# A change to a kernel

A Trainium2 kernel in raw Bass for eight cores. Each change is traced through the code before it is run; then its result is given, and at the end why.

## The inputs

From the reference program:

~~~python
D_MODEL = 1024
BATCH = 2
SEQ = 8192
DEPTH = 1
GRID_W = 64
CTX_LEN = 256
HEAD_DIM = 64
N_Q_HEADS = 8
N_KV_HEADS = 2
GQA_GROUP = N_Q_HEADS // N_KV_HEADS
WINDOW = 128
BLOCK = 128
ROPE_BASE = 10000.0
ROPE_PAIRS = HEAD_DIM // 4
N_GMLP_GROUPS = 8
GMLP_GROUP_DIM = 64
GMLP_WIDTH = N_GMLP_GROUPS * GMLP_GROUP_DIM
CHUNK = 128
FFN_HIDDEN = ((8 * D_MODEL // 3 + 255) // 256) * 256
Q_W = N_Q_HEADS * HEAD_DIM
KV_W = N_KV_HEADS * HEAD_DIM
IN_SPLITS = (Q_W, Q_W + KV_W, Q_W + 2 * KV_W, Q_W + 2 * KV_W + GMLP_WIDTH,
             Q_W + 2 * KV_W + 2 * GMLP_WIDTH, Q_W + 2 * KV_W + 2 * GMLP_WIDTH + D_MODEL)
IN_W = Q_W + 2 * KV_W + 2 * GMLP_WIDTH + 2 * D_MODEL
LN_EPS = 1e-5
NEG_INF = -1e30
DEEPNORM_ALPHA = (2 * DEPTH) ** 0.25
DEEPNORM_BETA = (8 * DEPTH) ** -0.25
kernel_name = 'hybrid_window_gqa_gmlp_dit_block'
def setup_inputs(seed: int = 0) -> dict:
    key = jax.random.key(seed)
    ks = jax.random.split(key, 21)
    f32 = jnp.float32
    def nrm(k, shape, s):
        return jax.random.normal(k, shape, f32) * s
    return {
        'x': nrm(ks[0], (BATCH, SEQ, D_MODEL), 1.0),
        'c': nrm(ks[1], (BATCH, D_MODEL), 1.0),
        'ctx': nrm(ks[2], (BATCH, CTX_LEN, D_MODEL), 1.0),
        'c_ctx': nrm(ks[3], (D_MODEL,), 1.0),
        'w_ada': nrm(ks[4], (DEPTH, D_MODEL, 6 * D_MODEL), 0.5 * D_MODEL ** -0.5),
        'b_ada': nrm(ks[5], (DEPTH, 6 * D_MODEL), 0.02),
        'w_in': nrm(ks[6], (DEPTH, D_MODEL, IN_W), D_MODEL ** -0.5),
        'attn_sink': nrm(ks[7], (DEPTH, N_Q_HEADS), 0.5),
        'gmlp_ln_g': 1.0 + nrm(ks[8], (DEPTH, GMLP_WIDTH), 0.02),
        'gmlp_ln_b': nrm(ks[9], (DEPTH, GMLP_WIDTH), 0.02),
        'w_spatial': nrm(ks[10], (DEPTH, N_GMLP_GROUPS, CHUNK, CHUNK), CHUNK ** -0.5),
        'b_spatial': 1.0 + nrm(ks[11], (DEPTH, N_GMLP_GROUPS, CHUNK), 0.02),
        'w_branch_a': nrm(ks[12], (DEPTH, Q_W, D_MODEL), Q_W ** -0.5),
        'w_branch_b': nrm(ks[13], (DEPTH, GMLP_WIDTH, D_MODEL), GMLP_WIDTH ** -0.5),
        'w_out': nrm(ks[14], (DEPTH, D_MODEL, D_MODEL), DEEPNORM_BETA * D_MODEL ** -0.5),
        'ln1_g': 1.0 + nrm(ks[15], (DEPTH, D_MODEL), 0.02),
        'ln1_b': nrm(ks[16], (DEPTH, D_MODEL), 0.02),
        'w_ffn_in': nrm(ks[17], (DEPTH, D_MODEL, 2 * FFN_HIDDEN), D_MODEL ** -0.5),
        'w_ffn_out': nrm(ks[18], (DEPTH, FFN_HIDDEN, D_MODEL), DEEPNORM_BETA * FFN_HIDDEN ** -0.5),
        'ln2_g': 1.0 + nrm(ks[19], (DEPTH, D_MODEL), 0.02),
        'ln2_b': nrm(ks[20], (DEPTH, D_MODEL), 0.02),
    }
~~~

## The kernel

This version passes the check below. Parts that the changes do not touch are left out, as marked.

~~~python
import numpy as np
from contextlib import ExitStack
import concourse.bass as bass
import concourse.mybir as mybir
from concourse.bass_utils import run_bass_kernel_spmd
F32 = mybir.dt.float32
BF16 = mybir.dt.bfloat16
AF = mybir.ActivationFunctionType
ALU = mybir.AluOpType
NCORES = 8
D = 1024
T = 2048
NT = 16
NTG = 4
TH = 2304
CTX = 256
FFH = 2816
NR = 11
NEARLY = 7
ALPHA = 2.0 ** 0.25
EPS = 1e-5
SEQ = 8192
EXPSET = ('exp',)
GELUSET = ('gelu',)
SILUSET = ('silu',)
TANHSET = ('exp', 'gelu', 'silu')
class Tile:
    def __init__(self, spots):
        self.spots = spots
        self.spot = None
        self.givers = 0
        self.left = 0
        self.gave = []
def flat(ops):
    out = []
    stack = [ops]
    while stack:
        a = stack.pop()
        if a is None:
            continue
        if isinstance(a, Op):
            out.append(a)
        else:
            stack.extend(a)
    return out
class Op:
    def __init__(self, eng, prio, cost, fn, after, behind, takes, gives, tab, key, nbytes):
        self.eng, self.prio, self.cost, self.fn = eng, prio, cost, fn
        self.takes, self.gives, self.tab, self.key, self.nbytes = takes, gives, tab, key, nbytes
        self.after = flat(after)
        self.behind = flat(behind)
        self.next = []
        self.open = 0
        self.done = None
        self.tick = None
        self.num = 0
        self.swap = 4.0
class Plan:
    ENG = ('pe', 'act', 'dve', 'pool', 'sp')
    LAG = {'pe': 0.24, 'act': 0.10, 'dve': 0.10, 'pool': 1.2, 'sp': 0.1}
    SLACK = {'pe': 0.12, 'act': 0.15, 'dve': 0.15, 'pool': 0.2, 'sp': 0.05}
    def __init__(self):
        self.ops = []
        self.q = {e: [] for e in self.ENG}
        self.seq = []
    def op(self, eng, prio, cost, fn, after=(), behind=(), takes=(), gives=(), tab=None):
        o = Op(eng, prio, cost, fn, after, behind, list(takes), list(gives), tab, None, 0)
        for t in o.gives:
            t.givers += 1
        o.num = len(self.ops)
        self.ops.append(o)
        return o
    def dma(self, eng, prio, kb, fn, key, after=(), behind=(), takes=(), gives=()):
        o = Op(eng, prio, 0.06 if eng == 'sp' else 0.9, fn, after, behind, list(takes), list(gives), None, key, kb * 1024)
        for t in o.gives:
            t.givers += 1
        o.num = len(self.ops)
        self.ops.append(o)
        return o
    def arrange(self):
        unit_free = {}
        unit_of = {}
        now = {e: 0.0 for e in self.ENG}
        ready = {e: [] for e in self.ENG}
        table = [None]
        flights = {'pool': [], 'sp': []}
        def share(now_):
            at = {'pool': 0, 'sp': 0}
            rest = {e: flights[e][0][1].nbytes if flights[e] else 0 for e in flights}
            t = 0.0
            while any(at[e] < len(flights[e]) for e in flights):
                live = [e for e in flights if at[e] < len(flights[e]) and flights[e][at[e]][0] <= t]
                coming = [flights[e][at[e]][0] for e in flights if at[e] < len(flights[e]) and flights[e][at[e]][0] > t]
                if not live:
                    t = min(coming)
                    continue
                rate = 320e3 if len(live) == 1 else 150e3
                step = min([rest[e] / rate for e in live] + [c - t for c in coming])
                t += step
                for e in live:
                    rest[e] -= step * rate
                    if rest[e] < 1.0:
                        o = flights[e][at[e]][1]
                        if o.done is None or o.done > now_:
                            o.done = t + 1.2
                        at[e] += 1
                        rest[e] = flights[e][at[e]][1].nbytes if at[e] < len(flights[e]) else 0
        for o in self.ops:
            o.open = len(o.after) + len(o.behind)
            for a in o.after + o.behind:
                a.next.append(o)
            for t in o.takes:
                t.left = t.givers
        for o in self.ops:
            if o.open == 0:
                ready[o.eng].append(o)
        def spot_for(t, busy):
            best = None
            for s in t.spots:
                if any(unit_of.get(u) is not None or u in busy for u in s):
                    continue
                at = max([unit_free.get(u, (0.0, ()))[0] for u in s])
                if best is None or at < best[0]:
                    best = (at, s)
            return best
        def estimate(o):
            at = now[o.eng]
            for a in o.after:
                at = max(at, a.done + (0.02 if a.eng == o.eng and a.key is None and o.eng == 'pe' else self.LAG[a.eng] if a.key is None else 0.1))
            busy = set()
            spots = []
            for t in o.takes:
                b = spot_for(t, busy)
                if b is None:
                    return None
                at = max(at, b[0])
                busy.update(b[1])
                spots.append(b[1])
            return at, spots
        left = len(self.ops)
        while left:
            best = None
            for e in self.ENG:
                cand = []
                for o in ready[e]:
                    r = estimate(o)
                    if r is None:
                        continue
                    at, spots = r
                    if o.tab is not None and table[0] not in o.tab:
                        at += o.swap
                    cand.append((at, o, spots))
                if not cand:
                    continue
                lo = min(c[0] for c in cand) + self.SLACK[e]
                c = min((c for c in cand if c[0] <= lo), key=lambda c: (c[1].prio, c[1].num))
                if best is None or c[0] < best[0]:
                    best = c
            if best is None:
                raise RuntimeError('stuck')
            at, o, spots = best
            e = o.eng
            if o.tab is not None and table[0] not in o.tab:
                at += 1.3 - o.swap
                table[0] = o.tab[0]
            ready[e].remove(o)
            for t, s in zip(o.takes, spots):
                t.spot = s
                for u in s:
                    for g in unit_free.get(u, (0.0, ()))[1]:
                        if g not in o.after:
                            o.after.append(g)
                    unit_of[u] = t
            now[e] = at + o.cost
            if o.key is not None:
                flights[e].append((at + (3.8 if e == 'pool' else 1.8), o))
                share(at)
            else:
                o.done = at + o.cost
            o.start = at
            for t in o.gives:
                t.left -= 1
                t.gave.append(o)
                if t.left == 0:
                    when = max(g.done + (self.LAG[g.eng] if g.key is None else 0.1) for g in t.gave)
                    for u in t.spot:
                        unit_of[u] = None
                        unit_free[u] = (when, tuple(t.gave))
            self.q[e].append(o)
            self.seq.append(o)
            left -= 1
            for n in o.next:
                n.open -= 1
                if n.open == 0:
                    ready[n.eng].append(n)
        self.span = max(o.done for o in self.ops)
    def emit(self, nc, es):
        awaited = set()
        for e in self.ENG:
            for o in self.q[e]:
                for a in o.after:
                    awaited.add(a)
        count = {}
        for e in self.ENG:
            for o in self.q[e]:
                if o.key is not None:
                    k = 'd_' + (o.key if isinstance(o.key, str) else o.key())
                    count[k] = count.get(k, 0) + 16
                    o.tick = (k, count[k])
                elif o in awaited:
                    k = 's_' + e
                    count[k] = count.get(k, 0) + 1
                    o.tick = (k, count[k])
        sems = {k: es.enter_context(nc.semaphore(k)) for k in count}
        known = {e: {} for e in self.ENG}
        waits = {}
        for o in self.seq:
            k = known[o.eng]
            ws = []
            for a in sorted(o.after, key=lambda a: -a.done):
                if a.eng == o.eng == 'pe':
                    continue
# ... lines 223 to 239 left out
        for e in self.ENG:
            def body(engine, e=e):
                for o in self.q[e]:
                    for s, n in waits[o]:
                        engine.wait_ge(sems[s], n)
                    ins = o.fn(engine)
                    if o.tick is not None:
                        ins.then_inc(sems[o.tick[0]], 16 if o.key is not None else 1)
                if e == 'sp':
                    for k, n in sorted(final.items()):
                        engine.wait_ge(sems[k], n)
            reg[e](body)
def layout():
    L = {}
    at = 0
    def put(name, n):
        nonlocal at
        L[name] = at
        at += (n + 31) // 32 * 32
    put('ident', 256); put('identf', 512); put('masks', 1024)
    put('esink', 32); put('esk', 32); put('modc', 384); put('badac', 384); put('sc', 32); put('cvec', 64)
    put('epsv', 32); put('neghalf', 32)
    put('stt', 12 * 64); put('mv', 12 * 32); put('dens', 4 * 64)
    put('bsbc', 2048); put('wst', 2048)
    at = (at + 63) // 64 * 64
    put('h', 32768)
    put('qg', 32768)
    put('vn', 16384)
    put('kT', 4608); put('vaug', 4768); put('kcT', 512); put('vcaug', 544)
    put('pt', 10240); put('sbt', 4096); put('yatm', 2048)
    assert at - L['kT'] >= 16384 + 8192 + 2048
    put('u', 0)
    L['end'] = L['u'] + 92 * 1024
    assert L['end'] <= 207 * 1024, L['end']
    return L
def build_nc():
    nc = bass.Bass("TRN2", target_bir_lowering=False)
    es = ExitStack()
    P = Plan()
    L = layout()
    def din(name, shape):
        return nc.dram_tensor(name, list(shape), F32, kind="ExternalInput").ap()
# ... lines 282 to 303 left out
    out_d = nc.dram_tensor("out", [T, D], F32, kind="ExternalOutput").ap()
    arena = es.enter_context(nc.sbuf_tensor("arena", [128, 207 * 512], BF16))
    psum = es.enter_context(nc.psum_tensor("psum", [128, 4096], F32))
    def V(off, dt, *shape):
        n = int(np.prod(shape))
        a = arena[:, off // 2: off // 2 + n * (2 if dt == F32 else 1)]
        if dt == F32:
            a = a.bitcast(F32)
        if len(shape) == 2:
            a = a.rearrange('p (a b) -> p a b', a=shape[0])
        elif len(shape) == 3:
            a = a.rearrange('p (a b c) -> p a b c', a=shape[0], b=shape[1])
        return a
    def bank(t):
        b = t.spot[0][1]
        return psum[:, b * 512: b * 512 + 512 * len(t.spot)]
    def bankb(t):
        return bank(t).bitcast(BF16)
    def banks(*bs):
        return Tile([(('ps', b),) for b in bs])
    def pairs(*bs):
        return Tile([(('ps', b), ('ps', b + 1)) for b in bs])
    def slot(name, *ids):
        return Tile([((name, i),) for i in ids])
    def sid(t):
        return t.spot[0][1]
    U0 = L['u']
    KB = 1024
# ... lines 332 to 351 left out
    wst = V(L['wst'], BF16, 8, 128)
    hT = V(L['h'], BF16, 8, T)
    qg = [(V(L['qg'] + 8 * KB * g, BF16, 4, 512), V(L['qg'] + 8 * KB * g + 4 * KB, BF16, 4, 512)) for g in range(NTG)]
    vn = V(L['vn'], BF16, NT, 512)
# ... lines 356 to 374 left out
    def act_cost(n, ptrs=0):
        return 0.19 + 0.093 * ptrs + n / 1200.0
    lane = {'pool': [], 'sp': []}
    def queue(eng, prio, kb, fn, key, after=(), takes=(), apart=False):
        o = P.dma(eng, prio, kb, fn, key, after=after, behind=[] if apart else lane[eng][-1:], takes=takes)
        if not apart:
            lane[eng].append(o)
        return o
    def load(eng, prio, kb, dst, src, key, **kw):
        if eng == 'pool':
            return queue('pool', prio, kb, lambda e: e.dma_start(out=dst, in_=src, max_dma_last_dim=4096), key, **kw)
        return queue('sp', prio, kb, lambda e: e.dma_start(out=dst, in_=src), key, **kw)
    ld_cvec = load('sp', 0.0, 8, cvec, cvec_d, 'cvec')
    ld_badac = load('sp', 0.1, 48, badac.rearrange('p a b c -> p (a b c)'), badac_d, 'badac')
# ... lines 389 to 392 left out
    op_sc = P.op('act', 0.0, 0.3, lambda e: e.activation(out=sc, in_=cvec, func=AF.Silu), after=[ld_cvec], tab=SILUSET)
    modc_ready = {}
    ada_last = []
    def ada(n, kinds, prio, spots, after=(), psb=(4, 5), apart=False):
# ... lines 397 to 400 left out
        ps = banks(*psb)
        def mm(e):
            wb = V(o_a4[sid(w)], BF16, 8, 256)
            b = bank(ps)
            for i in range(2):
                for k in range(8):
                    ins = e.matmul(b[:, 2 * i:2 * i + 2], lhsT=wb[:, k, i * 128:(i + 1) * 128], rhs=sc[:, k:16:8],
                                   start=(k == 0), stop=(k == 7))
            return ins
# ... lines 410 to 413 left out
        else:
            pick = lambda v: v[:, ka:ka + 2, ca, :]
        modc_ready[kinds[0]] = modc_ready[kinds[1]] = P.op('dve', prio - 40, 0.2, lambda e: e.tensor_tensor(
            out=pick(modc), in0=bank(ps)[:, 0:4].rearrange('p (a b) -> p a b', a=2), in1=pick(badac), op=ALU.add),
            after=[m, plus_one], gives=[ps])
# ... lines 419 to 421 left out
    def stat(prio, srcs, n, after, eps, halves=False):
        w = len(srcs)
        st = Tile([tuple(('st', i + x) for x in range(w)) for i in range(0, 12, w)])
        m = 6 * n // 512
        b = []
        for i, src in enumerate(srcs):
            def f(e, hs, i=i, src=src):
                for h in hs:
                    ins = e.bn_stats(out=stt[:, sid(st) + i, 6 * h:6 * h + 6], in_=src()[:, 512 * h:512 * h + 512])
                return ins
            if halves:
                a = []
                for h in range(2):
                    a.append(P.op('dve', prio, 0.66, lambda e, f=f, h=h: f(e, [h]), after=[after[i][h]], behind=a,
                                  takes=[st] if h == 0 else []))
            else:
                a = P.op('dve', prio, 0.66 * n / 512, lambda e, f=f: f(e, range(n // 512)), after=after[i], takes=[st] if i == 0 else [])
            b.append(P.op('dve', prio - 40, 0.21, lambda e, i=i: e.bn_aggr(
                out=mv[:, sid(st) + i, 0:2], in_=stt[:, sid(st) + i, 0:m]), after=[a]))
        v = P.op('dve', prio - 40, 0.17, lambda e: e.tensor_scalar(
            out=mv[:, sid(st):sid(st) + w, 4], in0=mv[:, sid(st):sid(st) + w, 1], scalar1=eps, scalar2=None, op0=ALU.add), after=b)
        r = P.op('pool', prio - 40, 0.75, lambda e: e.tensor_tensor(
            out=mv[:, sid(st):sid(st) + w, 2], in0=mv[:, sid(st):sid(st) + w, 4], in1=neghalf[:, 0:w], op=ALU.pow),
            after=[v, ms_nh])
        mean_ready[r] = b
        return r, st
    def mean_of(st, i=0):
        return mv[:, sid(st) + i, 0:1]
    def rstd_of(st, i=0):
        return mv[:, sid(st) + i, 2:3]
    def minus_of(st, i=0):
        return mv[:, sid(st) + i, 3:4]
    def minus(st, prio, r, w=1):
        return P.op('dve', prio, 0.17, lambda e: e.scalar_tensor_tensor(
            out=mv[:, sid(st):sid(st) + w, 3], in0=mv[:, sid(st):sid(st) + w, 0], scalar=-1.0,
            in1=mv[:, sid(st):sid(st) + w, 2], op0=ALU.mult, op1=ALU.mult), after=[r])
    xn_of = {}
    xn_last = [None]
    t_h = {}
    def norm_pair(name, i0, srcs, prio, engs, after=(), room=(0, 1, 2, 3)):
        xs, xvs, lds = [], [], []
        for i in range(2):
            x = slot('xr', *room)
            lds.append(queue('sp', prio, 512, lambda e, x=x, i=i: e.dma_start(out=V(o_xr[sid(x)], F32, 1024), in_=srcs[i]),
                             'x_%s_%d' % (name, i0 + i), after=after, takes=[x]))
            xs.append(x)
            xvs.append(lambda x=x: V(o_xr[sid(x)], F32, 1024))
        r, st = stat(prio, xvs, 1024, [[ld] for ld in lds], EPS)
        m = minus(st, prio, r, 2) if 'act' in engs else None
        for i in range(2):
            xb = slot('xnb', 0, 1, 2, 3)
            xbv = lambda xb=xb: V(o_xnb[sid(xb)], BF16, 1024)
            order = [xn_last[0]]
            if engs[i] != 'act':
                n = P.op(engs[i], prio, 0.83 if engs[i] == 'dve' else 4.0, lambda e, i=i, xbv=xbv: e.tensor_scalar(
                    out=xbv(), in0=xvs[i](), scalar1=mean_of(st, i), scalar2=rstd_of(st, i), op0=ALU.subtract, op1=ALU.mult),
                    after=[r], behind=order, takes=[xb], gives=[xs[i], st])
            else:
                n = P.op('act', prio, 1.24, lambda e, i=i, xbv=xbv: e.activation(
                    out=xbv(), in_=xvs[i](), func=AF.Identity, scale=rstd_of(st, i), bias=minus_of(st, i)),
                    after=[m], behind=order, takes=[xb], gives=[xs[i], st])
            xn_of['%s_%d' % (name, i0 + i)] = (n, xb, [])
            xn_last[0] = n
        return lds
    def turn(names, prio, c2, put, psb=(4, 5)):
        ps = banks(*psb)
        def f(e):
            b = bankb(ps)
            for ci in range(2):
                for i, nm in enumerate(names):
                    xb = V(o_xnb[sid(xn_of[nm][1])], BF16, 1024)
                    c = 2 * c2 + ci
                    ins = e.transpose(b[:, ci * 512 + i * 128: ci * 512 + (i + 1) * 128], xb[:, c * 128:(c + 1) * 128], ident)
            return ins
        tr = P.op('pe', prio, 0.5, f, after=[xn_of[n][0] for n in names] + [ld_ident], takes=[ps],
                  gives=[xn_of[n][1] for n in names])
        for nm in names:
            xn_of[nm][2].append(tr)
        put(ps, tr)
    def modulate_out(e, eng, dst, src, ks, kb, c, which):
        if eng == 'act':
            return e.activation(out=dst, in_=src, func=AF.Identity, scale=modc[:, ks, c, which:which + 1],
                                bias=modc[:, kb, c, which:which + 1])
        return e.tensor_scalar(out=dst, in0=src, scalar1=modc[:, ks, c, which:which + 1],
                               scalar2=modc[:, kb, c, which:which + 1], op0=ALU.mult, op1=ALU.add)
    t_hal, t_hc = {}, {}
    tr_last = []
    alternate = lambda n: ['dve' if (c + 1) * n // 8 > c * n // 8 else 'act' for c in range(8)]
    HALEV = alternate(4)
    HEV = {1: alternate(4), 2: alternate(4), 3: alternate(4)}
    for i in (0, 2):
        norm_pair('0', i, [xh[(i + x + 1) * 128:(i + x + 2) * 128, :] for x in range(2)], 0.2 + i * 0.1, ('dve', 'dve'))
    raw0 = {}
    for c2 in range(4):
        def put0(ps, tr, c2=c2):
            for ci in range(2):
                c = 2 * c2 + ci
                raw0[c] = P.op('act', 1.0 + c * 0.1, 0.55, lambda e, ci=ci, c=c: e.activation(
                    out=hT[:, c, 0:512], in_=bankb(ps)[:, ci * 512:(ci + 1) * 512], func=AF.Copy), after=[tr], gives=[ps])
        turn(['0_%d' % i for i in range(4)], 1.0 + c2 * 0.1, c2, put0, (4, 5, 6, 7))
    ada_ld = []
    for c in range(8):
        ada_ld.append(ada(c, [(0, c), (1, c)], 0.5 + c, range(8), psb=(0, 1, 2, 3)))
        t_h[(0, c)] = P.op('dve', 1.5 + c, 0.41, lambda e, c=c: modulate_out(
            e, 'dve', hT[:, c, 0:512], hT[:, c, 0:512], 1, 0, c, 0), after=[raw0[c], modc_ready[(0, c)], modc_ready[(1, c)]])
    ld_wq = [load('pool', 11 + p, 512, wq[:, 2 * p:2 * p + 2].rearrange('p a b -> p (a b)'), wq_d[p], 'wq%d' % p) for p in range(4)]
    ld_wkv = [load('pool', 16 + 0.1 * p, 512, wkv[:, 4 * p:4 * p + 4].rearrange('p a b -> p (a b)'), wkv_d[p], 'wkv%d' % p) for p in range(2)]
    ld_wu = [load('pool', 18 + m, 512, wu[:, m].rearrange('p a b -> p (a b)'), wu_d[m], 'wu%d' % m) for m in range(4)]
    ms_v = P.op('pool', 5, 0.3, lambda e: e.memset(vaug[:, :, :, 64:66], 1.0))
    ms_vc = P.op('pool', 5, 0.2, lambda e: e.memset(vcaug[:, :, :, 64:66], 1.0))
    def norm_group(name, srcs, prio, after, engs=('act', 'act'), room=(0, 1, 2, 3)):
        lds = []
        for i in (0, 2):
            lds += norm_pair(name, i, srcs[i:i + 2], prio + 0.1 * i, engs, after, room)
        tds = []
        for i in range(4):
            n, xb, turned_by = xn_of['%s_%d' % (name, i)]
            if name != 'hal':
                dst = lambda i=i: hT[:, :, int(name) * 512 + i * 128: int(name) * 512 + (i + 1) * 128]
            else:
                dst = lambda i=i: (hal if i < 2 else hcT)[:, :, i % 2 * 128:(i % 2 + 1) * 128]
            td = P.dma('sp', prio + 0.5, 256, lambda e, xb=xb, dst=dst: e.dma_start_transpose(
                out=dst(), in_=V(o_xnb[sid(xb)], BF16, 1024)), lambda xb=xb: 'xnb%d' % sid(xb), after=[n], gives=[xb])
            tr_last.append(td)
            turned_by.append(td)
            tds.append(td)
        for c in range(8):
            need = [modc_ready[(kd, c)] for kd in (0, 1)]
            if name == 'hal':
                eng = HALEV[c]
                cost = 0.58 if eng == 'act' else 0.3
                t_hal[c] = P.op(eng, prio + 0.6, cost, lambda e, c=c, eng=eng: modulate_out(
                    e, eng, hal[:, c, :], hal[:, c, :], 1, 0, c, 0), after=tds[:2] + need)
                t_hc[c] = P.op(eng, prio + 0.6, cost, lambda e, c=c, eng=eng: modulate_out(
                    e, eng, hcT[:, c, :], hcT[:, c, :], 1, 0, c, 1), after=tds[2:] + need)
            else:
                g = int(name)
                eng = HEV[g][c]
                cost = 0.82 if eng == 'act' else 0.55
                t_h[(g, c)] = P.op(eng, prio + 0.6, cost, lambda e, c=c, eng=eng, g=g: modulate_out(
                    e, eng, hT[:, c, g * 512:(g + 1) * 512], hT[:, c, g * 512:(g + 1) * 512], 1, 0, c, 0),
                    after=tds + need)
        return lds
    norm_group('1', [xh[(5 + i) * 128:(6 + i) * 128, :] for i in range(4)], 20, [], ('dve', 'act'), (4, 5, 6, 0, 1, 2, 3))
    ld_rope = queue('sp', 14, 576, lambda e: e.dma_start(out=rope.rearrange('p a b -> p (a b)'), in_=rope_d), 'rope', after=[ada_ld[5]])
    ld_esink = load('sp', 17, 4, esink, esink_d, 'esink')
    op_esk = P.op('act', 60, 0.2, lambda e: e.activation(out=esk, in_=esink, func=AF.Exp), after=[ld_esink], tab=EXPSET)
    ld_identf = load('sp', 17, 64, identf, ident_d, 'identf')
    ld_gl = load('sp', 16.5, 512, V(U0 + 44 * KB, F32, 1024), gl_d, 'gl', after=[ld_wu[1]])
    norm_group('2', [xh[(9 + i) * 128:(10 + i) * 128, :] for i in range(4)], 29, [ld_wu[3]], ('act', 'act'))
    norm_group('hal', [xh[0:128, :], xh[17 * 128:18 * 128, :], ctxb[0:128, :], ctxb[128:256, :]], 30, [ld_wu[3]], ('act', 'act'))
    ld_bsbc = load('sp', 17, 256, bsbc, bsbc_d, 'bsbc')
    ld_wvb = queue('pool', 16, 2048, lambda e: e.dma_start(
        out=wvb.rearrange('p a b -> p (a b)'), in_=wvb_d, max_dma_last_dim=4096), 'wvb', after=[])
    ld_wst = load('pool', 22.1, 512, wst.rearrange('p a b -> p (a b)'), wst_d, 'wst')
    ld_masks = load('pool', 22, 256, masks.rearrange('p a b -> p (a b)'), masks_d, 'masks')
    ZPOOL = 0
    MASKPE = 0
    PU = (0, 1, 2, 3)
    t_q, t_k, t_gu, t_v, t_vc, t_vn = {}, {}, {}, {}, {}, {}
    wq_done, wkv_done, wu_done, wvb_done, rope_done = [], [], [], [], []
    gelus = {g: [] for g in range(NTG)}
    hal_done, rt_done, raw_done, gv_done = [], [], [], []
    qk_mm = []
    def rotate(prio, after, srcs, nt, heads, t0, step, gives, dst, wait):
        n = nt * heads * 64
        rt = slot('rt', 0, 1)
        def rot(h):
            v = V(o_mg + 4 * KB * sid(rt) + 2 * KB * h, F32, n)
            return v.rearrange('p (t x d) -> p t x d', t=nt, d=32)
        def table(h):
            v = rope[:, t0:t0 + step * (nt - 1) + 1:step, 32 * h:32 * h + 32]
            return v.unsqueeze(2).to_broadcast([128, nt, 2 * heads, 32])
        a = P.op('dve', prio - 40, n / 512.0 * 0.55 + 0.14, lambda e: e.tensor_tensor(
            out=rot(0), in0=srcs(), in1=table(0), op=ALU.mult), after=after + [ld_rope], takes=[rt])
        b = P.op('dve', prio - 40, n / 512.0 * 0.55 + 0.14, lambda e: e.tensor_tensor(
            out=rot(1), in0=srcs(), in1=table(1), op=ALU.mult), after=[a], gives=gives)
        rope_done.append(b)
        qr = slot('qr', 0, 1)
        res = lambda: V(o_sg + 6 * KB + KB * sid(qr), BF16, n).rearrange('p (x h d) -> p x h d', h=2, d=32)
        half = lambda v, h: v.rearrange('p t (x h) d -> p (t x) h d', h=2)[:, :, h]
        sums = []
        for h, op in ((0, ALU.subtract), (1, ALU.add)):
            sums.append(P.op('pool', prio - 40, n / 1024.0 * 1.3 + 0.2, lambda e, h=h, op=op: e.tensor_tensor(
                out=res()[:, :, h], in0=half(rot(0), h), in1=half(rot(1), 1 - h), op=op), after=[a, b], behind=list(sums),
                takes=[qr] if h == 0 else [], gives=[rt]))
        rt_done.extend(sums)
        td = P.dma('sp', prio - 40, n / 4, lambda e: e.dma_start_transpose(out=dst, in_=V(o_sg + 6 * KB + KB * sid(qr), BF16, n)),
                   lambda: 'qr%d' % sid(qr), after=sums + [wait], gives=[qr])
        raw_done.append(td)
        return td
    def hg(g):
        return lambda k: hT[:, k, g * 512:(g + 1) * 512]
    def hneed(g):
        return [t_h[(g, c)] for c in range(8)]
    def kv_out(prio, ps, after, nt, t0, step, dst, ms):
        src = lambda: bank(ps)[:, 0:256 * nt].rearrange('p (t y) -> p t y', t=nt)
        tv = P.op('act', prio - 40, act_cost(128 * nt), lambda e: e.activation(
            out=vaug[:, t0:t0 + step * (nt - 1) + 1:step, :, 0:64],
            in_=src()[:, :, 128:256].rearrange('p t (a b) -> p t a b', a=2), func=AF.Copy), after=after + [ms], gives=[ps])
        tk = rotate(prio, after + [tv], lambda: src()[:, :, 0:128].rearrange('p t (x d) -> p t x d', d=32), nt, 2, t0, step, [ps], dst, None)
        for i in range(nt):
            t_v[t0 + step * i] = tv
        return tk
    def proj_qk(g, prio, busy=()):
        ps = pairs(4, 6) if g == 0 else pairs(0, 2)
        def f(e):
            for i in range(4):
                for k in range(8):
                    ins = e.matmul(bank(ps)[:, i * 256:(i + 1) * 256], lhsT=hT[:, k, (4 * g + i) * 128:(4 * g + i + 1) * 128],
                                   rhs=wkv[:, k], start=(k == 0), stop=(k == 7))
            return ins
        last = [P.op('pe', prio, 3.46, f, after=hneed(g) + ld_wkv, takes=[ps])]
        wkv_done.extend(last)
        qk_mm.append(last[0])
        t_k[g] = kv_out(prio, ps, last, 4, 4 * g + 1, 1, kT[:, 128 + g * 512: 640 + g * 512].rearrange('p (a b) -> p a b', a=4), ms_v)
        qs = [banks(*PU) for i in range(4)]
        mm = {}
        for p in range(4 if g == 0 else 1):
            ks = range(2 * p, 2 * p + 2) if g == 0 else range(8)
            for i in range(4):
                def f(e, i=i, ks=ks):
                    for k in ks:
                        ins = e.matmul(bank(qs[i]), lhsT=hT[:, k, (4 * g + i) * 128:(4 * g + i + 1) * 128],
                                       rhs=wq[:, k], start=(k == 0), stop=(k == 7))
                    return ins
                mm[i] = P.op('pe', prio + 0.5 + 0.5 * i, 0.217 * len(ks), f, after=[t_h[(g, k)] for k in ks] +
                             [ld_wq[k // 2] for k in ks] + [mm.get(i)], takes=[qs[i]] if p == 0 else [])
        for i in range(4):
# ... lines 651 to 654 left out
    def proj_u(g, prio, busy=()):
        for m in range(4):
            pu = banks(*PU)
            def f(e, m=m, pu=pu):
                for k in range(8):
                    ins = e.matmul(bank(pu), lhsT=wu[:, m, k], rhs=hT[:, k, g * 512:(g + 1) * 512], start=(k == 0), stop=(k == 7))
                return ins
            mm = P.op('pe', prio + m, 1.73, f, after=hneed(g) + [ld_wu[m]], takes=[pu])
# ... lines 663 to 667 left out
    def proj_v(g, prio, busy=()):
        for i in range(4):
            j = 4 * g + i
            pb = banks(*PU)
            def f(e, j=j, pb=pb):
                for k in range(8):
                    ins = e.matmul(bank(pb), lhsT=hT[:, k, j * 128:(j + 1) * 128], rhs=wvb[:, k], start=(k == 0), stop=(k == 7))
                return ins
            mm = P.op('pe', prio + i, 1.73, f, after=hneed(g) + [ld_wvb], takes=[pb])
# ... lines 677 to 682 left out
            me = 'dve' if i % 2 == 0 else 'pool'
            if me == 'dve' or not ZPOOL:
                mi = minus(st, prio + i - 20, r)
                z = P.op('act', prio + i - 20, 0.82, lambda e, st=st, gvs=gvs: e.activation(
# ... lines 687 to 700 left out
    def fh(e):
        for i in range(2):
            for k in range(8):
                ins = e.matmul(bank(ph)[:, i * 256:(i + 1) * 256], lhsT=hal[:, k, i * 128:(i + 1) * 128], rhs=wkv[:, k],
                               start=(k == 0), stop=(k == 7))
        return ins
# ... lines 707 to 709 left out
    def fkc(e):
        for k in range(8):
            ins = e.matmul(bank(pc)[:, 0:256], lhsT=wkv[:, k, 0:128], rhs=hcT[:, k, :], start=(k == 0), stop=(k == 7))
        return ins
# ... lines 714 to 716 left out
    def fvc(e):
        for i in range(2):
            for k in range(8):
                ins = e.matmul(bank(pvc)[:, i * 128:(i + 1) * 128], lhsT=hcT[:, k, i * 128:(i + 1) * 128], rhs=wkv[:, k, 128:256],
                               start=(k == 0), stop=(k == 7))
        return ins
# ... lines 723 to 725 left out
        after=[mvc, ms_vc], gives=[pvc])
# ... lines 727 to 730 left out
    c1 = P.op('dve', 58, 0.5, lambda e: e.tensor_copy(out=gl2(0), in_=glb), after=[ld_gl], takes=[gh])
    c2 = P.op('dve', 58, 0.75, lambda e: e.tensor_tensor(out=gl2(1), in0=glb, in1=gl2(0), op=ALU.subtract), after=[c1])
    pg = banks(*PU)
    def fgl(e):
        for c in range(4):
            for gi in range(2):
                for h in range(2):
                    x = (2 * c + gi) * 64
                    ins = e.matmul(bank(pg)[gi * 64:(gi + 1) * 64, c * 128:(c + 1) * 128],
                                   lhsT=gl2(h)[:, x:x + 64], rhs=wst[:, 2 * c + gi, :], start=(h == 0), stop=(h == 1))
        return ins
    m1 = P.op('pe', 58, 0.7, fgl, after=[c1, c2, ld_wst, ld_bsbc], takes=[pg], gives=[gh])
    t_bs = P.op('dve', 58, 0.69, lambda e: e.tensor_tensor(out=bsbc, in0=bank(pg), in1=bsbc, op=ALU.add),
                after=[m1, ld_bsbc], gives=[pg])
    glb_done = [c2]
    shut = V(U0 + 46 * KB, BF16, 4, 128)
    t_shut = P.op('dve', 58.5, 0.4, lambda e: e.tensor_scalar(
        out=shut, in0=masks, scalar1=-1.0, scalar2=1e30, op0=ALU.add, op1=ALU.mult), after=[ld_masks, c2])
    shut_done = []
    proj_qk(1, 62)
    ld_x3 = norm_group('3', [xh[(13 + i) * 128:(14 + i) * 128, :] for i in range(4)], 64, [ld_wu[1]], ('act', 'act'), room=(7, 8, 0, 1, 2, 3))
    turned = [t_h[(g, c)] for g in (2, 3) for c in range(8)]
    for n in range(4):
        ada(8 + n, [(2, 2 * n), (2, 2 * n + 1)], 30 + n, (0, 1), after=[ld_x3[1]])
    def spread(kind, half, prio, psb, dst, after):
        ps = banks(*psb)
        def f(e):
            for i in range(4):
                c = half * 4 + i
                ins = e.matmul(bank(ps)[:, i * 128:(i + 1) * 128],
                               lhsT=modc[:, kind, c, 0:1].to_broadcast([128, 128]), rhs=identf, start=True, stop=True)
            return ins
        m = P.op('pe', prio, 1.0, f, after=[modc_ready[(kind, half * 4 + i)] for i in range(4)] + [ld_identf],
                 behind=after, takes=[ps])
        return P.op('dve', prio, 0.66, lambda e: e.tensor_copy(out=dst[:, half * 512:(half + 1) * 512], in_=bank(ps)),
                    after=[m, after], gives=[ps])
# ... lines 767 to 793 left out
    def attend(j, prio, S, X, pts):
# ... lines 795 to 798 left out
        ready_p, pt_of = {}, {}
        for n, (kd, s) in enumerate(order):
            i = j + s
            if kd == 'w':
                ks = kT[:, i * 128:(i + 1) * 128]
                if i == 0:
# ... lines 805 to 815 left out
            mi = None
            if kd == 'w' and s != 1:
                mi = (0 if j == 0 else 1) if s == 0 else (3 if j == NT - 1 else 2)
            ex = []
            for kv in ((0,), (1,)) if j < 4 else ((0, 1),):
                sp = banks(*S) if j < 4 else pairs(*S)
                def f(e, sp=sp, ks=ks, kv=kv, mi=mi if j < MASKPE else None):
                    b = bank(sp)
                    for i, x in enumerate(kv):
                        ins = e.matmul(b[:, i * 512:(i + 1) * 512], lhsT=ks[x * 64:(x + 1) * 64, :],
                                       rhs=qv[x * 64:(x + 1) * 64, :, jt * 128:(jt + 1) * 128], start=True, stop=mi is None)
                        if mi is not None:
                            ins = e.matmul(b[:, i * 512:(i + 1) * 512], lhsT=ident,
                                           rhs=shut[:, mi:mi + 1, :].to_broadcast([128, 4, 128]), start=False, stop=True)
                    return ins
                mm = P.op('pe', prio + n * 0.1, 0.42 if mi is not None and j < MASKPE else 0.2 * len(kv), f, after=need + tile_q(j) + ([t_shut] if mi is not None and j < MASKPE else []),
                          behind=[s_last, gelus[(1, 2, 3)[min(j // 2, 2)]]], takes=[sp])
                s_last = mm
                x = P.op('act', prio + n * 0.1, 1.03 if len(kv) == 2 else 0.62, lambda e, ptv=ptv, sp=sp, kv=kv: e.activation(
                    out=ptv()[:, 4 * kv[0]:4 * kv[0] + 4 * len(kv)].rearrange('p a b -> p (a b)'), in_=bank(sp), func=AF.Exp, scale=0.125),
                    after=[mm, hal_done if j < 4 else xn_free], behind=list(ex), takes=[pt] if kv[0] == 0 else [], gives=[sp], tab=EXPSET)
                x.swap = 0.0 if j in (0, 2, 4) and n == 0 else 4.0
                ex.append(x)
            exps.append(mm)
            if mi is not None and j < MASKPE:
                shut_done.append(mm)
            elif mi is not None:
                me = 'dve' if s == 2 and j >= 4 else 'pool'
                ex = P.op(me, prio + n * 0.1, 1.1 if me == 'dve' else 2.2, lambda e, ptv=ptv, mi=mi: e.tensor_tensor(
                    out=ptv(), in0=ptv(), in1=masks[:, mi:mi + 1, :].to_broadcast([128, 8, 128]), op=ALU.mult),
# ... lines 846 to 853 left out
        for kv in range(2):
            ob = banks(*X)
            def f(e, kv=kv, ob=ob):
                b = bank(ob).rearrange('p (a b) -> p a b', a=4)
                for h in range(4):
                    for x, n in enumerate(pv_order):
                        kd, s = order[n]
                        pt = pt_of[n]
                        pv = V(o_pt[sid(pt)], BF16, 8, 128)
                        vs = vaug[:, j + s, kv, 0:65] if kd == 'w' else vcaug[:, s, kv, 0:65]
                        ins = e.matmul(b[:, h, 0:65], lhsT=pv[:, kv * 4 + h, :], rhs=vs, start=(x == 0), stop=(x == 4))
                return ins
# ... lines 866 to 882 left out
        def fg(e):
            for c in range(4):
                for gi in range(2):
                    ins = e.matmul(bank(gb)[gi * 64:(gi + 1) * 64, c * 128:(c + 1) * 128],
                                   lhsT=vn[:, j, (2 * c + gi) * 64:(2 * c + gi + 1) * 64], rhs=wst[:, 2 * c + gi, :], start=True, stop=True)
            return ins
# ... lines 889 to 920 left out
    def merge(m, g, prio, psb):
# ... lines 922 to 925 left out
        for n, (kind, base) in enumerate((('a', 8), ('b', 16))):
            ps = banks(*psb)
            def f(e, ps=ps, base=base):
                for k in range(8):
                    ins = e.matmul(bank(ps), lhsT=wc1[m][:, base + k], rhs=hT[:, k, g * 512:(g + 1) * 512],
                                   start=(k == 0), stop=(k == 7))
                return ins
# ... lines 933 to 943 left out
            def f(e, ps=ps, n=n):
                for k in range(4):
                    ins = e.matmul(bank(ps), lhsT=wc1[m][:, 4 * n + k], rhs=qg[g][n][:, k, :], start=(k == 0), stop=(k == 3))
                return ins
# ... lines 948 to 961 left out
    xb_last = []
    def residual(g, base, step, psb, tb, ld_ln):
        tiles = []
        for i in range(4):
            t = 4 * g + i
            prio = base + step * i - i
            xs = xm[g][:, i, :]
            ld = P.dma('sp', prio + i, 512, lambda e, xs=xs, t=t: e.dma_start(out=xs, in_=xh[(t + 1) * 128:(t + 2) * 128, :]),
# ... lines 970 to 973 left out
                def f(e, ps=ps, h=h, i=i):
                    for k in range(8):
                        ins = e.matmul(bank(ps), lhsT=mg[g][:, k, i * 128:(i + 1) * 128], rhs=woutb[:, k, h * 512:(h + 1) * 512],
                                       start=(k == 0), stop=(k == 7))
                    return ins
# ... lines 979 to 997 left out
            td = P.dma('sp', prio + i, 256, lambda e, xbv=xbv, t=t: e.dma_start_transpose(
                out=hT[:, :, t * 128:(t + 1) * 128], in_=xbv()), lambda xb=xb: 'xb%d' % sid(xb),
                after=[n] + [h_done[(m_, g)] for m_ in range(8)], gives=[xb])
            tr_last.append(td)
# ... lines 1002 to 1005 left out
            for c in range(8):
                t_h2[(g, i // 2, c)] = P.op('act', prio + i, 0.57 if 'act' == 'act' else 0.41, lambda e, c=c, cut=cut: modulate_out(
                    e, 'act', hT[:, c, cut], hT[:, c, cut], 4, 3, c, 0),
                    after=tiles[-2:] + [modc_ready[(3, c)], modc_ready[(4, c)]])
    for m in range(8):
        merge(m, 0, 140.0 + 3 * m, (0, 1))
    ada_all = list(ada_last)
    ld_ln1 = load('sp', 200, 1024, V(o_m, F32, 2048), ln1_d, 'ln1', after=ada_all + t_wo)
    MU, DU = (0, 1, 2, 3), (4, 5, 6, 7)
# ... lines 1015 to 1037 left out
    g2bc = V(L['bsbc'], F32, 1024)
    gmlp_done = list(t_yb.values()) if isinstance(t_yb, dict) else list(t_yb)
    t_g2 = [spread(5, h, 480, DU, g2bc, gmlp_done) for h in range(2)]
    ld_ln2 = load('sp', 640, 1024, V(o_m, F32, 2048), ln2_d, 'ln2', after=[t_xm[t] for t in range(NT)] + tr_last, apart=True)
# ... lines 1042 to 1045 left out
    def weights(r, prio):
        s = r % 4
        w1v[r] = V(o_w1[s], BF16, 8, 512)
        w2v[r] = V(o_w2[s], BF16, 2, 1024)
        ld_w1[r] = load('pool', prio, 2048, w1v[r].rearrange('p a b -> p (a b)'), wff1_d[r], 'w1_%d' % r, after=w1_free[s])
        st = V(o_wo + 8 * KB * (r % 2), F32, 2, 1024)
        ld = load('sp', prio, 1024, st.rearrange('p a b -> p (a b)'), wff2_d[r], 'w2_%d' % r,
                  after=[stage_busy[r % 2] or wo_all])
        t_w2[r] = P.op('pool', prio + 1, 4.6, lambda e: e.tensor_tensor(
            out=w2v[r], in0=st, in1=g2bc.unsqueeze(1).to_broadcast([128, 2, 1024]), op=ALU.mult),
            after=[ld, t_g2, w2_free[s]])
        stage_busy[r % 2] = t_w2[r]
# ... lines 1058 to 1061 left out
    def gu(r, fi, t0, nt, prio, dst, after):
        pg, pu = banks(*MU), banks(*MU)
        n = 128 * nt
        h2 = lambda k: hT[:, k, t0 * 128:t0 * 128 + n]
        need = [t_h2[(t // 4, t % 4 // 2, c)] for t in range(t0, t0 + nt, 2) for c in range(8)]
        def f(e, ps=None, lo=0):
            for k in range(8):
                ins = e.matmul(bank(ps)[:, 0:n], lhsT=w1v[r][:, k, lo:lo + 128], rhs=h2(k), start=(k == 0), stop=(k == 7))
            return ins
# ... lines 1071 to 1083 left out
    def dn(rounds, t, prio, last=False):
        xs = xm[t // 4][:, t % 4, :]
        i = t % 4
        for h in range(2):
            ps = banks(*DU)
            def f(e, ps=ps, h=h):
                n = 0
                for r in rounds:
                    for fi in range(2):
                        ins = e.matmul(bank(ps), lhsT=actv[(r, fi, t)],
                                       rhs=w2v[r][:, fi, h * 512:(h + 1) * 512], start=(n == 0), stop=(n == 2 * len(rounds) - 1))
                        n += 1
                return ins
            mm = P.op('pe', prio, 0.433 * len(rounds), f, after=[t_act[(r, fi, t)] for r in rounds for fi in range(2)] +
                      [t_w2[r] for r in rounds], takes=[ps])
            for r in rounds:
# ... lines 1100 to 1153 left out
    base = 600.0 + 50 * NEARLY
    def late_gu(t0, nt, prio, step):
        for n, r in enumerate(late):
            for fi in range(2):
                lo = t0 % 4 * 128
                gu(r, fi, t0, nt, prio + step * (2 * n + fi), buf[t0 // 4 % 2][:, n, fi, lo:lo + 128 * nt], bfree[t0 // 4 % 2])
    def late_dn(t0, nt, prio, step):
        done = []
        for t in range(t0, t0 + nt):
            dn(late, t, prio + step * (t - t0))
            final(t, prio + step * (t - t0))
            done += dn_mm[(late[0], t)]
        bfree[t0 // 4 % 2] = done
# ... lines 1167 to 1180 left out
def _rope_table(start):
    pos = np.arange(start - 128, start - 128 + TH)
    inv = 10000.0 ** (-np.arange(16, dtype=np.float64) / 16)
    ang = np.concatenate([(pos // 64)[:, None] * inv, (pos % 64)[:, None] * inv], 1)
    both = np.concatenate([np.cos(ang), np.sin(ang)], 1).astype(np.float32)
    return np.ascontiguousarray(both.reshape(18, 128, 64).transpose(1, 0, 2)).reshape(128, 18 * 64)
HEAD_ORDER = list(range(0, 16)) + list(range(32, 48)) + list(range(16, 32)) + list(range(48, 64))
def prep_inputs(inp):
# ... lines 1189 to 1197 left out
    def ktile(w):
        n = w.shape[1]
        return np.ascontiguousarray(w.reshape(8, 128, n).transpose(1, 0, 2)).reshape(128, 8 * n)
    def part(kind, cc):
        return w_ada[:, kind * 1024 + cc * 128: kind * 1024 + (cc + 1) * 128]
# ... lines 1203 to 1255 left out
    for core in range(NCORES):
# ... lines 1257 to 1260 left out
        lo = max(start - 128, 0)
        hi = min(start + T + 128, SEQ)
        xhalo[lo - (start - 128): hi - (start - 128)] = x[b, lo:hi]
        cv = np.zeros((128, 16), np.float32)
# ... lines 1265 to 1268 left out
        m.update(xh=xhalo, ctxb=np.ascontiguousarray(ctx[b]), cvec=cv, rope=_rope_table(start),
                 masks=np.ascontiguousarray(mk))
        in_maps.append(m)
    return in_maps
_NC_CACHE = {}
def kernel(**inputs):
    in_maps = prep_inputs(inputs)
    if 'nc' not in _NC_CACHE:
        _NC_CACHE['nc'] = build_nc()
    nc = _NC_CACHE['nc']
    res = run_bass_kernel_spmd(nc, in_maps, core_ids=list(range(NCORES)))
    out = np.zeros((2, SEQ, D), np.float32)
    for core in range(NCORES):
        b = core // 4
        seg = core % 4
        out[b, seg * T:(seg + 1) * T] = res.results[core]["out"]
    return out
~~~

## The check

Each version is built for the chip and then run in the instruction-level simulator with its race detector on. The run must end, and the outputs must be finite and agree with the reference within bounds. A version can fail by a data race, a semaphore race, a deadlock, NaN or inf, wrong values, a read of memory that it has not written, or a refusal by the build. The simulator fills memory that was never written with NaN and refuses most reads of bytes that still belong to an earlier tile. The race detector takes semaphore waits and drains, with what follows from them, as order. Queue order serves between TensorE's matmuls and transposes, except in the row-tile case below; on another engine it does not order a compute instruction's write after an earlier compute instruction's read, whatever the distance. It also counts as data races, when nothing orders them, two engines on one PSUM bank and 32-partition quadrant, reads included; two matmuls from different row tiles of one tiling mode into one bank and quadrant; and two Pool instructions in which different Q7 cores both read or both write the same 16 partitions, the cores being counted from each operand's start partition. A wait on an engine's compute instruction covers its earlier compute instructions. Most reads of SBUF or PSUM bytes last written under another tensor's name are refused, padding included.

## Change 1, to the kernel above

~~~diff
--- before.py
+++ after.py
@@ -94,11 +94,13 @@
                 if not live:
                     t = min(coming)
                     continue
-                rate = 320e3 if len(live) == 1 else 150e3
-                step = min([rest[e] / rate for e in live] + [c - t for c in coming])
+                rate = {e: 320e3 if len(live) == 1 else 150e3 for e in live}
+                if len(live) == 2 and not isinstance(flights['sp'][at['sp']][1].key, str):
+                    rate = {'sp': 21e3, 'pool': 300e3}
+                step = min([rest[e] / rate[e] for e in live] + [c - t for c in coming])
                 t += step
                 for e in live:
-                    rest[e] -= step * rate
+                    rest[e] -= step * rate[e]
                     if rest[e] < 1.0:
                         o = flights[e][at[e]][1]
                         if o.done is None or o.done > now_:
@@ -533,6 +535,17 @@
         lds = []
         for i in (0, 2):
             lds += norm_pair(name, i, srcs[i:i + 2], prio + 0.1 * i, engs, after, room)
+        if name == '1':
+            for c2 in range(4):
+                def put(ps, tr, c2=c2):
+                    for ci in range(2):
+                        c = 2 * c2 + ci
+                        eng = HEV[1][c]
+                        t_h[(1, c)] = P.op(eng, prio + 0.6, 0.78 if eng == 'act' else 0.61, lambda e, ci=ci, c=c, eng=eng: modulate_out(
+                            e, eng, hT[:, c, 512:1024], bankb(ps)[:, ci * 512:(ci + 1) * 512], 1, 0, c, 0),
+                            after=[tr] + [modc_ready[(kd, c)] for kd in (0, 1)], gives=[ps])
+                turn(['1_%d' % i for i in range(4)], prio + 0.5, c2, put)
+            return lds
         tds = []
         for i in range(4):
             n, xb, turned_by = xn_of['%s_%d' % (name, i)]
~~~

### Trace

1. The diff, hunk by hunk.
- Hunk 1, in `share` inside `arrange`: `rate` becomes a dictionary per queue. When both queues are live and the head `sp` DMA has a callable key, the rates are 21e3 and 300e3. It touches the estimated `o.done` only.
- Hunk 2, in `norm_group`: for `name == '1'` the four `dma_start_transpose` ops and their in-place modulation are replaced by four `turn` calls (PE transposes into banks `psb=(4, 5)`). Each call has two evacuations, with engines from `HEV[1]`, writing `hT[:, c, 512:1024]`. It touches PSUM banks 4 and 5, the `xnb` slots, `t_h[(1, c)]`, `tr_last` and `modc`.

2. Hunk 1. Can the new rates break the planner? `rate` has an entry for every live `e`. With `len(live) == 2` both queues are live, so `flights['sp'][at['sp']]` is in range. Both rates are positive, so `step` is finite. The waits come from `o.after` and from the `gave` lists in `unit_free`, and times only choose order and spots. In `emit`, `a.done` is a sort key. The rest of `emit` is left out (lines 223 to 239). The hunk moves the schedule and drops no edge in the printed lines.

3. Hunk 2, engines. `alternate(4)` gives `'dve'` when `(c + 1) * 4 // 8 > c * 4 // 8`.
- c=0: 0 > 0 is false, so act. c=1: 1 > 0, so dve.
- c=2: 1 > 1 is false, so act. c=3: 2 > 1, so dve.
- c=4: 2 > 2, act. c=5: 3 > 2, dve.
- c=6: 3 > 3, act. c=7: 4 > 3, dve.

With `c = 2 * c2 + ci`, every `turn` call has ci=0 on ScalarE and ci=1 on VectorE.

4. Hunk 2, banks. `turn` makes one tile, `ps = banks(*psb)`, whose spots are single banks: 4 or 5. `bank(t)` is 512 fp32 columns, 2 KiB per partition, and `bankb` views it as 1024 bf16. The transposes write `b[:, ci * 512 + i * 128: ci * 512 + (i + 1) * 128]`. For ci=0 that is bf16 0 to 511 (bytes 0 to 1023), and for ci=1 it is 512 to 1023 (bytes 1024 to 2047). Both halves lie in the same bank on all 128 partitions. At c2=0, op c=0 reads `bankb(ps)[:, 0:512]` on ScalarE and op c=1 reads `bankb(ps)[:, 512:1024]` on VectorE. The pairs (2, 3), (4, 5) and (6, 7) repeat this for c2=1, 2 and 3, each pair in one bank.

5. What orders the two readers of one bank? Each has `after=[tr] + [modc_ready[(kd, c)] for kd in (0, 1)]`, with no `behind` and no `takes`. The planner adds edges only for `o.takes`, so neither gets a further wait. `tr` is the common producer and says nothing of the order between the readers. `modc_ready[(kd, c)]` is a VectorE op from `ada(c, ...)` whose printed waits are `[m, plus_one]`. The ScalarE op for c=0 waits on VectorE's `modc_ready[(0, 0)]`. That op is far earlier than the VectorE evacuation for c=1, which itself needs `tr`. The VectorE op for c=1 has no ScalarE op in its list at all.

6. Could a wait on a neighbour supply the order by chance? A wait on an engine's compute instruction covers its earlier compute instructions. Order would need one of two things. Either ScalarE, before its evacuation, waits, directly or through another engine's waits, on the c=1 evacuation or a VectorE op queued after it, or VectorE, before its evacuation, waits in the same way on the c=0 evacuation or a ScalarE op queued after it. Both evacuations become ready at the same `tr`, at priority 20.6, provided `modc_ready` for both columns is done. Group 1 is normalised after group 0 and its loads sit behind earlier `sp` loads. For c2=0 the `modc_ready` ops of c=0 and c=1 belong to the first `ada` calls. Each engine then takes its evacuation soon after `tr`, and no printed op sits between them to carry a wait. For a later pair a late `ada(7)` might separate the two, but all four pairs would need such an accident. The Trainium skill, page "PSUM — Partial Sum Buffer", states that ScalarE and VectorE reading one bank and quadrant at once collide, even on disjoint columns. The check counts this as a data race. The existing `put0` has both readers on `'act'`, so this pairing on a `turn` bank is new.

7. Bank hand-over. Both evacuations carry `gives=[ps]`, so `givers` is 2. The next taker of bank 4 or 5 receives both ops in `after` through `unit_free`. The PE write into a reused bank therefore waits on both readers, and `tr` waits on the earlier givers by its `takes=[ps]`. This side holds.

8. The `xnb` slots. Each `xb` of group 1 is now given by four `tr` ops, `gives=[xn_of[n][1] for n in names]`. All four slots must be held at once by `1_0` to `1_3`. There are four slots, 0 to 3, and group 0 frees them after its four turns. `behind=order` with `xn_last` keeps groups 2, hal and 3 from taking a slot before `1_3` does. Each `tr` waits on all four normalising ops, so reads follow writes, and the next writer waits on the four `tr` ops. No cycle arises here.

9. Is a planner stall possible on banks 4 and 5? `proj_qk(0)` takes `pairs(4, 6)` and its readers depend on `ld_rope`, `ms_v` and the `rt` and `qr` slots, not on `t_h[(1, c)]`. The evacuations need `ada(0..7)`, which use `psb=(0, 1, 2, 3)`. Holders of 4 and 5 release without group 1, as far as the printed lines go. The later `ada(8 + n)` calls wait on `ld_x3[1]` and part of `ada` is left out.

10. Operands and values. The source is a bf16 PSUM read, with `modc` pointer scalars in SBUF and a bf16 SBUF output, so there is one PSUM tensor input. Slices start at byte 0 or 1024, aligned. Column `i * 128 + p` of half ci holds token p of tile `1_i` for feature chunk c, which matches `hT[:, c, 512 + i * 128 + p]`. The kinds `1, 0` and `which=0` equal those of the removed op. `hT[:, c, 512:1024]` is written whole by `t_h[(1, c)]` before `hneed(1)` readers.

11. Removed waits. Four transposes leave `tr_last`, read by `ld_ln2`. The list keeps those of groups 2, hal, 3 and `residual`. The group 1 `xnb` reads are now PE ops that precede the next slot takers, so they are ordered before those later transposes. `turned` uses groups 2 and 3 only. Other users of these lists are in left-out lines.

12. Weighing. Values, operands, slot hand-over and the timing hunk close on printed lines. The open fault is steps 4 to 6: a ScalarE read and a VectorE read of the same PSUM bank, on all four quadrants, in each of four `turn` calls, with only `tr` as a shared predecessor. An accidental order for all four pairs is unlikely. The forecast is a data race by PSUM bank conflict on bank 4 or 5, first at the pair c=0 and c=1.

Verdict before the run: it fails with a data race (chance of passing: 6 in 100).

### Result

The version failed with a data race.

~~~text
PsumBankConflict: PSUM bank conflict (core 0): DVE READ(psum) and the earlier Activation READ(psum) both use PSUM bank 4, partitions 0-31, and nothing orders them: the earlier instruction is Activation instruction #12 and engine DVE is only synchronized with Activation instructions through #11.
Prior Instruction I-6000 : ACT Activation out=[dt.bfloat16@arena_set+4672:[[105984, 128], [1, 512]]] in=[dt.bfloat16@psum_set+4096:[[8192, 128], [1, 512]], dt.float32@arena_set+464:[[52992, 128], [1, 1]], dt.float32@arena_set+480:[[52992, 128], [1, 1]], 0] func=ActivationFunctionType.Identity  update:S[s_act]++1
Current Instruction I-6905 : DVE TensorScalarPtr out=[dt.bfloat16@arena_set+6720:[[105984, 128], [1, 512]]] in=[dt.bfloat16@psum_set+4608:[[8192, 128], [1, 512]], dt.float32@arena_set+482:[[52992, 128], [1, 1]], dt.float32@arena_set+466:[[52992, 128], [1, 1]]] op0=AluOpType.mult reverse0=False op1=AluOpType.add reverse1=False apply_transpose=False is_tensor_scalar_addr=False is_scalar_tensor_tensor=False is_tensor_tensor_scan=False negate_second_output=False  update:S[s_dve]++1
~~~

## Trying a fix

Steps 4 to 6 found this fault. Activation #12 (`I-6000`, c=0, `psum_set+4096`) and the DVE read (`I-6905`, c=1, `psum_set+4608`) share bank 4, while DVE is synchronized only through #11. Each `turn` bank needs one reader engine, so `HEV[1]` must alternate by pair.

~~~diff
--- before.py
+++ after.py
@@ -511,5 +511,5 @@
     alternate = lambda n: ['dve' if (c + 1) * n // 8 > c * n // 8 else 'act' for c in range(8)]
     HALEV = alternate(4)
-    HEV = {1: alternate(4), 2: alternate(4), 3: alternate(4)}
+    HEV = {1: ['act', 'act', 'dve', 'dve'] * 2, 2: alternate(4), 3: alternate(4)}
     for i in (0, 2):
         norm_pair('0', i, [xh[(i + x + 1) * 128:(i + x + 2) * 128, :] for x in range(2)], 0.2 + i * 0.1, ('dve', 'dve'))
~~~

Each pair (2 * c2, 2 * c2 + 1) now has one reader engine, and the next taker of the bank waits on both `gives` ops. ScalarE and VectorE still do four evacuations each, and only group 1 reads `HEV[1]`. The engine change moves the planned order, so a missing edge elsewhere or in a left-out line may show, and the detector may have stopped before a second fault. No space or semaphore name is added. A pass is likely. Chance of passing: 83 in 100.

The patched version passed the check.

The run confirms that one reader engine per bank cures the fault; the patched version was not run on a chip. The pass also covers the timing hunk, which no run tested alone. The four-to-four split stays; the overlap of ScalarE and VectorE within one pair is given up. "`HEV[1]` must alternate by pair" is too strong: one engine for all eight, or a wait between the two readers, would also order them.

## Why change 1 failed

The PSUM page of the Trainium skill gives the rule: two engines may not use one bank and quadrant at once, reads of disjoint columns included. Before the change `put0` kept both readers on `'act'`, and the alternating `HEV` ops read `hT` in SBUF.

On a chip the fault would show when the reads overlap: the skill reports status 1004 and mostly wrong read data (not run for this kernel).

The trace in hindsight. Steps 3 to 6 decided it: the engine table, the single bank and the absence of an edge between the two readers. The result settles the doubt of step 6 about an accidental order for the reported pair, c=0 and c=1 in bank 4: none arose there. The message says nothing of the other three pairs. Step 2 rested partly on the left-out part of `emit`, steps 5 and 9 on `ada`, and step 11 on unseen users of the lists. The timing in steps 5 and 6 ("far earlier", "soon after `tr`") was estimated. The patched version changes only the engine choice, so the check found nothing in the places that steps 2 and 7 to 11 closed. The trace named no second fault, and none showed.

To carry over. When a step that alternates ScalarE and VectorE is moved from an SBUF source to a PSUM source, work out the bank of each slice. Readers of one bank and quadrant need the same engine or a wait between them, even on disjoint columns.
